# A change to a kernel

A Trainium2 kernel in raw Bass. Each change is traced through the code before it is run; then its result is given, and at the end why.

## The inputs

From the reference program:

~~~python
D_MODEL = 1024
BATCH = 1
SEQ = 512
DEPTH = 1
DEC_BATCH = 8
DEC_SEQ = 1
PAST_LEN = 512
PAGE_SIZE = 128
SSD_HEADS = 16
SSD_HEAD_DIM = 64
SSD_WIDTH = SSD_HEADS * SSD_HEAD_DIM
SSD_GROUPS = 2
SSD_STATE = 128
SSD_CONV = 4
SSD_CONV_DIM = SSD_WIDTH + 2 * SSD_GROUPS * SSD_STATE
SSD_CHUNK = 128
SC_WIDTH = 512
SC_CONV = 3
SB_HEADS = 8
SB_HEAD_DIM = 64
SB_WIDTH = SB_HEADS * SB_HEAD_DIM
SB_BLOCK = 128
SB_BIAS_INIT = -6.0
N_BRANCHES = 3
D_FF = 2816
EPS = 1e-6
IN_SPLITS = (N_BRANCHES * D_MODEL, SSD_WIDTH, SSD_CONV_DIM, SSD_HEADS,
             SC_WIDTH, SC_WIDTH, SC_WIDTH, SB_WIDTH, SB_WIDTH, SB_WIDTH)
IN_COLS = sum(IN_SPLITS)
kernel_name = "hybrid_ssd_shortconv_stickbreaking_macaron_step"
~~~

The reference program's inputs, by name, type and shape:

~~~text
x_prompt: float32 [1, 512, 1024]
x_sample: float32 [8, 1, 1024]
cache_sb_k: float32 [1, 40, 128, 8, 64]
cache_sb_v: float32 [1, 40, 128, 8, 64]
page_table: int32 [8, 4]
state_ssd: float32 [1, 8, 16, 64, 128]
state_ssd_conv: float32 [1, 8, 3, 1536]
state_sc_conv: float32 [1, 8, 2, 512]
ffn1_norm: float32 [1, 1024]
ffn1_w_gate: float32 [1, 1024, 2816]
ffn1_w_up: float32 [1, 1024, 2816]
ffn1_w_down: float32 [1, 2816, 1024]
mix_norm: float32 [1, 1024]
w_in: float32 [1, 1024, 8720]
gate_bias: float32 [1, 3072]
ssd_conv_w: float32 [1, 4, 1536]
ssd_conv_b: float32 [1, 1536]
ssd_dt_bias: float32 [1, 16]
ssd_a_log: float32 [1, 16]
ssd_d: float32 [1, 16]
ssd_norm: float32 [1, 1024]
sc_conv_w: float32 [1, 3, 512]
sb_q_norm: float32 [1, 64]
sb_k_norm: float32 [1, 64]
sb_logit_bias: float32 [1, 8]
w_proj_a: float32 [1, 1024, 1024]
w_proj_b: float32 [1, 512, 1024]
w_proj_c: float32 [1, 512, 1024]
w_out: float32 [1, 1024, 1024]
ffn2_norm: float32 [1, 1024]
ffn2_w_gate: float32 [1, 1024, 2816]
ffn2_w_up: float32 [1, 1024, 2816]
ffn2_w_down: float32 [1, 2816, 1024]
~~~

## The kernel

This version passes the check below. Parts that the changes do not touch are left out, as marked.

~~~python
from contextlib import ExitStack
import concourse.bass as bass
from concourse import mybir
F32 = mybir.dt.float32
F32R = mybir.dt.float32r
I32 = mybir.dt.int32
ALU = mybir.AluOpType
ACT = mybir.ActivationFunctionType
AX_X = mybir.AxisListType.X
ds = bass.ds
P = 128
D = 1024
NP = 512
NS = 8
T = NP + NS
# ... lines 16 to 20 left out
HD = 64
SB_HEADS = 8
SB_T = SB_HEADS * HD // P
PAGES = 4
SSD_HEADS = 16
SSD_T = SSD_HEADS * HD // P
GROUPS = 2
GT = SSD_T // GROUPS
CH = NP // P
XBC_T = SSD_T + 2 * GROUPS
# ... lines 31 to 51 left out
SLOTS = 4
# ... lines 53 to 65 left out
SCORE_AT = [0, 512, 1024, 896]
SCORE_W = [512, 384, 256, 128]
SCORES = 1280
SCORE_PARTS = (slice(640, SCORES), slice(0, 640))
# ... lines 70 to 72 left out
        self.sem, self.n = sem, n
    def now(self, i, k=0):
        return self.n * i + (self.n + k + 1)
    def before(self, i, k=0):
# ... lines 77 to 79 left out
        self.eng, self.sem, self.n, self.step = eng, sem, 0, 0
# ... lines 81 to 89 left out
def build(nc, ins, outs):
    ctx = ExitStack()
    with ctx:
# ... lines 93 to 112 left out
        after = sb("after", [P, P])
# ... lines 114 to 121 left out
        sb_bias = sb("sb_bias", [P, SB_HEADS])
        ssd_cols = sb("ssd_cols", [P, 2, SSD_T])
# ... lines 124 to 126 left out
        table = sb("table", [1, NS * PAGES], I32)
        ps = ctx.enter_context(nc.psum_tensor("ps", [P, 8, 512], F32))
# ... lines 129 to 146 left out
        zs, yb, yc, xb, qdec, dt_t, la_t, end_branch = plan(
            0, ("zs", [P, SSD_T, T], F32), ("yb", [P, SC_T, T], F32), ("yc", [P, SB_T, T], F32),
            ("xb", [P, XBC_T, 3 + T], F32), ("qdec", [P, SB_T, NS], F32), ("dt_t", [SSD_HEADS, T], F32),
            ("la_t", [SSD_HEADS, T], F32))
        ysq, ysum, _ = plan(4 * T * (SSD_T + SB_T + SC_T), ("ysq", [P, 2, T], F32), ("ysum", [P, GROUPS, T], F32))
        qr, kr, vr, qh, kh, v_tok, zb, lg, spl, strict, spl_hi, spl_lo, _ = plan(
            end_branch, ("qr", [P, T], F32), ("kr", [P, T], F32), ("vr", [P, T], F32), ("qh", [P, T], F32),
            ("kh", [P, T], F32), ("v_tok", [P, CH, P], F32), ("zb", [P, 2, SCORES], F32),
            ("lg", [P, 2, SCORES], F32), ("spl", [P, 2, SCORES], F32), ("strict", [P, P], F32),
            ("spl_hi", [P, 2, SCORES], F32R), ("spl_lo", [P, 2, SCORES], F32R))
        pages, q_row, qb, zd, lgd, spd, end_sample = plan(
            end_branch, ("pages", [P, SLOTS, PAGES, 512], F32), ("q_row", [SB_T * NS, P], F32),
            ("qb", [P, SB_T, NS, P], F32), ("zd", [P, PAGES, NS, SB_HEADS], F32),
            ("lgd", [P, PAGES, NS, SB_HEADS], F32), ("spd", [P, PAGES, NS, SB_HEADS], F32))
        expand, own, own_v, token_rows, wd4, at_ = plan(
            end_sample - 4 * 3 * 256 - 4 * NS * 512, ("expand", [SSD_HEADS, SSD_T, P], F32),
            ("own", [P, SB_HEADS, HD], F32), ("own_v", [P, NS // SLOTS, SB_HEADS * HD], F32),
            ("token_rows", [P, SLOTS], F32), ("wd4", [P, PAGES, SLOTS * SB_HEADS], F32))
        assert at_ <= end_sample - 4 * 3 * 256
        (bt, ct, dt_tok, la_tok, cs_tok, to_end, ch_dec, cs_t, sprev, scprev, cdec, ctmp, dtda, dtda_t, xdd, bc_row,
         sel_1, _) = plan(
            end_sample, ("bt", [P, GROUPS, NP], F32), ("ct", [P, GROUPS, NP], F32),
# ... lines 169 to 172 left out
            ("ctmp", [P, XBC_T, NS], F32), ("dtda", [P, SSD_T, 2, NS], F32), ("dtda_t", [SSD_HEADS, 2, NS], F32),
            ("xdd", [P, SSD_T, NS], F32), ("bc_row", [2 * GROUPS * NS, P], F32),
            ("sel_1", [SSD_HEADS, P], F32R))
        (sctail, b_tok, cb, xd, xde, hin, gbuf, csc, state, stmp, outer, bb, cbb, ydec, scx, sel_0, end_ssd) = plan(
            end_branch, ("sctail", [P, SC_T, 2 + NS], F32), ("b_tok", [P, GROUPS, CH, P], F32), ("cb", [P, GROUPS, NP], F32),
            ("xd", [P, 2, CH, P], F32), ("xde", [P, CH, P], F32),
            ("hin", [P, CH + 1, P], F32), ("gbuf", [P, 2, NP], F32), ("csc", [P, 2, NP], F32),
# ... lines 180 to 185 left out
        def x_tile(t):
            return xb[:, t, 0:NP]
        x_kept = nc.dram_tensor("x_kept", (P, DT, T), F32, kind="Internal").ap()
        bc_kept = nc.dram_tensor("bc_kept", (2 * GROUPS * NS, P), F32, kind="Internal").ap()
# ... lines 190 to 242 left out
        w_ready = signal("w_ready", 2)
        pv_done = signal("pv_done", 2)
# ... lines 245 to 259 left out
        wd4_ready = signal("wd4_ready", 1)
# ... lines 261 to 263 left out
        pvd_done = signal("pvd_done", SLOTS)
# ... lines 265 to 292 left out
        hin_ready = signal("hin_ready", 2)
        hfin_written = [sem("hfin_written0"), sem("hfin_written1")]
        sel_ready = signal("sel_ready", 4)
        cs_spread = signal("cs_spread", 4)
        seg_ready = signal("seg_ready", 4)
        decay_ready = signal("decay_ready", 4)
        ecs_ready = signal("ecs_ready", 4)
        csc_ready = signal("csc_ready", 4)
        g_ready = signal("g_ready", 4)
        y_summed = signal("y_summed", 2)
        y_ready = signal("y_ready", 2)
# ... lines 304 to 387 left out
        def branches_stored(eng):
            for written in state_written:
                eng.wait_ge(written, 16 * SC_T)
            eng.wait_ge(hfin_written[0], 16 * SSD_T)
# ... lines 392 to 396 left out
        def _(sp):
# ... lines 398 to 432 left out
            def load_pages(cache, i, b):
                for p in range(PAGES):
                    page = sp.value_load(table[0:1, ds(i * (SLOTS * PAGES) + b * PAGES + p, 1)], min_val=0,
# ... lines 436 to 458 left out
            with sp.Fori(0, NS // SLOTS) as i:
                for b in range(SLOTS):
                    sp.wait_ge(pages_used.sem, pages_used.now(NS // SLOTS - 1, b))
                    sp.wait_ge(pvd_done.sem, pvd_done.before(i, b))
# ... lines 463 to 466 left out
            sp.wait_ge(pvd_done.sem, pvd_done.now(NS // SLOTS - 1, SLOTS - 1))
# ... lines 468 to 475 left out
            def load_bc(g, k):
                rows = bc_kept[(GROUPS * k + g) * NS:(GROUPS * k + g + 1) * NS, :]
                sp.dma_start((bb, cbb)[k][:, :, :].rearrange("p b n -> p (b n)"),
                             rows.rearrange("b n -> (b n)").partition_broadcast(P)).then_inc(bc_landed[k], 16)
# ... lines 480 to 489 left out
            sp.dma_start(outs["ssd_conv_p"], xb[:, :, NP:NP + 3]).then_inc(out_written, 16)
            sp.dma_start(outs["ssd_conv_s"][:, :, 2, :], xb[:, :, 3 + NP:3 + T]).then_inc(out_written, 16)
# ... lines 492 to 494 left out
            for t in range(SSD_T):
# ... lines 496 to 501 left out
                if t < SSD_T - 1:
                    load_state(t + 1)
                sp.wait_ge(hin_ready.sem, hin_ready.now(0, t))
# ... lines 505 to 528 left out
        def _(act):
# ... lines 530 to 546 left out
            def ffn_a(n, u_a, o_a):
                def turn(a, i):
                    for j in range(4):
                        m = j // 2
                        h = 2 * i + (2 * a + m)
                        u, o = u_a + 4 * a + j, o_a + 4 * a + j
                        round_unit(u + 1, 4 * i, DT)
                        if a == 0 and j == 0:
                            inverse_rms(2 * (n - 1))
                            act.preload_act_table(ACT.Silu)
                        wait_output(act, o, 4 * i)
                        if j % 2 == 0:
                            nc.scalar.activation(silu[:, :], silu[:, :], ACT.Silu).then_inc(silu_ready, 1)
                        else:
                            nc.scalar.activation(hid_hi[:, ds(h, 1), :], prod[:, :].unsqueeze(1), ACT.Copy
                                                 ).then_inc(hid_hi_ready, 1)
                turn(0, 0)
                with act.Fori(0, FT // 2 - 1) as i:
                    turn(1, i)
# ... lines 566 to 582 left out
            with act.Fori(0, SB_T) as t:
                link.loop(t, 2 + 2 * 2 * 2)
                up = 8 * t
                def rms_inverse(k, dst):
                    act.wait_ge(qk_summed.sem, qk_summed.now(t, k))
                    link(nc.scalar.activation(halves(dst), ps[:, 4 + 2 * k:6 + 2 * k, 0:HALF], ACT.Ln,
                                              bias=eps[:, 0:1], scale=1.0 / HD))
                    nc.scalar.activation(dst, dst, ACT.Exp, scale=-0.5).then_inc(qk_root.sem, 1)
                def softplus_log(e):
                    for n, part in enumerate(SCORE_PARTS):
                        act.wait_ge(z_biased.sem, z_biased.now(t, 2 * e + n))
                        link(nc.scalar.activation(lg[:, e, part], zb[:, e, part], ACT.Abs))
# ... lines 595 to 602 left out
                def weights(e):
                    act.wait_ge(tail_taken.sem, tail_taken.now(t, e))
                    nc.scalar.activation(zb[:, e, :], zb[:, e, :], ACT.Exp).then_inc(w_exped.sem, 1)
# ... lines 606 to 645 left out
            nc.scalar.activation(dtda_t[:, 1, :], la_t[:, NP:T], ACT.Exp).then_inc(prep_a, 1)
# ... lines 647 to 684 left out
            def decays(t, e):
# ... lines 686 to 690 left out
                last.then_inc(seg_ready.sem, 1)
                nc.scalar.activation(csc[:, e, :], ps[:, (6, 4)[e], :], ACT.Exp).then_inc(ecs_ready.sem, 1)
                act.wait_ge(seg_ready.sem, seg_ready.now(0, h))
                nc.scalar.activation(gbuf[:, e, :], gbuf[:, e, :], ACT.Exp, scale=-1.0).then_inc(decay_ready.sem, 1)
            with act.Fori(0, NS // SLOTS) as i:
                def silu_x(b):
                    act.wait_ge(conv_ready.sem, conv_ready.now(i, b))
                    nc.scalar.activation(xb[:, ds(SLOTS * i + b, 1), 0:NP], (sq, sumsq)[b % 2][:, 0:NP].unsqueeze(1),
# ... lines 699 to 708 left out
            def square_y(t):
                act.wait_ge(y_ready.sem, y_ready.now(0, t))
# ... lines 711 to 714 left out
            act.wait_ge(pvd_done.sem, pvd_done.now(NS // SLOTS - 1, SLOTS - 1))
# ... lines 716 to 718 left out
            for t in range(SSD_T):
# ... lines 720 to 722 left out
                if t < SSD_T - 1:
# ... lines 724 to 737 left out
                if t % 2:
                    for n in squares_of(t):
                        if n < SSD_T - 1:
# ... lines 741 to 747 left out
            square_y(SSD_T - 1)
# ... lines 749 to 785 left out
        def _(dve):
# ... lines 787 to 792 left out
            nc.vector.memset(blocks[0:HD, 0:HD], 1.0)
            nc.vector.memset(blocks[HD:P, HD:P], 1.0).then_inc(consts_set, 1)
# ... lines 795 to 804 left out
            def ffn_a(n, u_a, o_a):
                def turn(a, i):
                    for j in range(4):
                        m = j // 2
                        h = 2 * i + (2 * a + m)
                        u, o = u_a + 4 * a + j, o_a + 4 * a + j
                        rest_unit(u + 1, 4 * i, DT)
                        if a == 0 and j == 0:
                            dve.wait_ge(rstd_ready, 2 * n - 1)
                        if j % 2 == 0:
                            wait_unit(dve, u, 4 * i)
                            scaled(halves(silu[:, :]), o).then_inc(acc_read, 1)
                        else:
                            dve.wait_ge(silu_ready, h + (1 + (n - 1) * FT))
                            link(nc.vector.tensor_tensor(silu[:, :], silu[:, :], rstd[:, :], ALU.mult))
                            wait_unit(dve, u, 4 * i)
                            nc.vector.tensor_tensor(halves(prod[:, :]), acc(o), halves(silu[:, :]), ALU.mult
                                                    ).then_inc(acc_read, 1)
                            dve.wait_ge(hid_hi_ready, h + (1 + (n - 1) * FT))
                            nc.vector.tensor_tensor(hid_lo[:, ds(h, 1), :], prod[:, :].unsqueeze(1),
                                                    hid_hi[:, ds(h, 1), :].bitcast(F32), ALU.subtract
                                                    ).then_inc(hid_ready, 1)
                turn(0, 0)
                with dve.Fori(0, FT // 2 - 1) as i:
                    link.loop(i, 2)
                    turn(1, i)
# ... lines 831 to 855 left out
            link(nc.vector.tensor_scalar(qk_g[:, 0:1], qk_g[:, 0:1], HD ** -0.5, None, ALU.mult))
# ... lines 857 to 862 left out
            with dve.Fori(0, SB_T) as t:
# ... lines 864 to 873 left out
                def bias_z(e):
                    dve.wait_ge(scored.sem, scored.now(t, e))
                    for part in SCORE_PARTS:
                        nc.vector.tensor_scalar(zb[:, e, part], flat[:, 2048 + part.start:2048 + part.stop],
# ... lines 878 to 885 left out
                def softplus(e):
                    for n, part in enumerate(SCORE_PARTS):
                        dve.wait_ge(log_ready.sem, log_ready.now(t, 2 * e + n))
                        link(nc.vector.scalar_tensor_tensor(spl[:, e, part], zb[:, e, part], 0.0, lg[:, e, part],
# ... lines 890 to 895 left out
                    link(nc.vector.scalar_tensor_tensor(zb[:, e, :], zb[:, e, :], 0.0, lg[:, e, :], ALU.min,
                                                        ALU.subtract))
                def take_tail(e):
                    dve.wait_ge(tail_summed.sem, tail_summed.now(t, e))
                    nc.vector.tensor_tensor(zb[:, e, :], zb[:, e, :], flat[:, 2048:2048 + SCORES], ALU.subtract
                                            ).then_inc(tail_taken.sem, 1)
                def mask_weights(e):
                    dve.wait_ge(w_exped.sem, w_exped.now(t, e))
                    mask_diagonal(zb[:, e, :], 0)
                    mask_diagonal(zb[:, e, :], 1).then_inc(w_ready.sem, 1)
# ... lines 906 to 914 left out
                link(nc.vector.tensor_copy(qdec[:, ds(t, 1), :], qh[:, NP:T].unsqueeze(1)))
# ... lines 916 to 923 left out
                nc.vector.tensor_copy(v_tok[:, :, :], ps[:, 7, :].rearrange("p (c d) -> p c d", c=CH)
# ... lines 925 to 943 left out
                dve.wait_ge(pv_done.sem, pv_done.now(t, 1))
                nc.vector.tensor_copy(yc[:, ds(t, 1), 0:NP], ps[:, 7:8, :]).then_inc(yc_ready.sem, 1)
# ... lines 946 to 952 left out
            def conv(dst, t):
                link(nc.vector.tensor_scalar(dst, xb[:, t, 0:NP], conv_w[:, 0, t:t + 1], conv_w[:, 4, t:t + 1],
                                             ALU.mult, ALU.add))
                for k in range(1, 4):
                    last = nc.vector.scalar_tensor_tensor(dst, xb[:, t, k:k + NP], conv_w[:, k, t:t + 1], dst,
# ... lines 958 to 975 left out
            nc.vector.tensor_copy(dtda_t[:, 0, :], dt_t[:, NP:T])
# ... lines 977 to 980 left out
            for k in range(GROUPS):
                conv(bt[:, k, :], SSD_T + k).then_inc(bc_conved, 1)
# ... lines 983 to 985 left out
            with dve.Fori(0, NS // SLOTS) as i:
                for b in range(SLOTS):
                    pass_gate(G_PRE + b, SLOTS * i)
                    dve.wait_ge(kq_ready.sem, kq_ready.now(i, b))
                    nc.vector.tensor_reduce(zd[:, :, ds(SLOTS * i + b, 1), :].rearrange("p g o h -> p (g o) h"),
                                            pages[:, b, :, :].rearrange("p g (h d) -> p g h d", d=HD), AX_X, ALU.add
                                            ).then_inc(pages_used.sem, 1)
            dve.wait_ge(pages_used.sem, pages_used.now(NS // SLOTS - 1, SLOTS - 1))
            nc.vector.tensor_tensor(zd[:, :, :, :].rearrange("p g b h -> p (g b) h"),
                                    zd[:, :, :, :].rearrange("p g b h -> p (g b) h"),
                                    sb_bias[:, :].unsqueeze(1).broadcast_to([P, PAGES * NS, SB_HEADS]), ALU.add
# ... lines 997 to 1011 left out
            conv(ct[:, 0, :], SSD_T + GROUPS).then_inc(bc_conved, 1)
            take_gate(U_GATE + G0_PREP, O_GATE + G0_PREP, G0_PREP)
            dve.wait_ge(taild_ready, 1)
            nc.vector.tensor_tensor(zd[:, :, :, :], zd[:, :, :, :],
                                    ps[:, 6, 0:PAGES * NS * SB_HEADS].rearrange("p (g b h) -> p g b h", g=PAGES, b=NS),
                                    ALU.subtract).then_inc(wd_raw, 1)
            rest_unit(U_GATE + G0_PREP + 2, 0, DT)
            conv(ct[:, 1, :], SSD_T + GROUPS + 1).then_inc(bc_conved, 1)
            take_gate(U_GATE + G0_PREP + 1, O_GATE + G0_PREP + 1, G0_PREP + 1)
            dve.wait_ge(prep_p, 3)
            link(nc.vector.tensor_copy(cs_t[:, 0:NP], ps[0:R, 4, :]))
            link(nc.vector.tensor_copy(cs_hi[:, 0:NP], cs_t[:, 0:NP]))
            nc.vector.tensor_tensor(cs_lo[:, 0:NP], cs_t[:, 0:NP], cs_hi[:, 0:NP].bitcast(F32), ALU.subtract
                                    ).then_inc(prep_d, 1)
            nc.vector.tensor_copy(dtda[:, :, :, :], ps[:, 5, 0:SSD_T * 2 * NS].rearrange(
                "p (t k b) -> p t k b", t=SSD_T, k=2)).then_inc(prep_d, 1)
            dve.wait_ge(cdec_ready, 1)
            dve.wait_ge(prep_d, 7)
            nc.vector.tensor_tensor(xdd[:, :, :], cdec[:, 0:SSD_T, :], dtda[:, :, 0, :], ALU.mult).then_inc(xdd_ready, 1)
            dve.wait_ge(bc_turned, 1)
            nc.vector.tensor_copy(bc_row[:, :], ps[0:2 * GROUPS * NS, 6, 0:P]).then_inc(bc_row_ready, 1)
            with dve.Fori(0, NS // SLOTS) as i:
                link.loop(i, 3 * SLOTS)
                dve.wait_ge(wd_ready, 1)
                nc.vector.tensor_copy(wd4[:, :, :].rearrange("p g (b h) -> p g b h", b=SLOTS),
                                      zd[:, :, ds(SLOTS * i, SLOTS), :]).then_inc(wd4_ready.sem, 1)
                for b in range(SLOTS):
# ... lines 1039 to 1041 left out
                    conved = (sq, sumsq)[b % 2][:, 0:NP].unsqueeze(1)
# ... lines 1043 to 1046 left out
                    link(nc.vector.tensor_scalar(conved, xb[:, t, 0:NP], conv_w[:, 0, t], conv_w[:, 4, t], ALU.mult,
                                                 ALU.add))
                    for k in range(1, 4):
                        tap_ = nc.vector.scalar_tensor_tensor(conved, xb[:, t, k:k + NP], conv_w[:, k, t], conved,
# ... lines 1051 to 1056 left out
                dve.wait_ge(pvd_done.sem, pvd_done.now(i, SLOTS - 1))
# ... lines 1058 to 1062 left out
            dve.wait_ge(pvd_done.sem, pvd_done.now(NS // SLOTS - 1, SLOTS - 1))
# ... lines 1064 to 1076 left out
            nc.vector.tensor_copy(yc[:, :, NP:T].rearrange("p t (i b) -> p t i b", i=NS // SLOTS),
# ... lines 1078 to 1081 left out
            dve.wait_ge(zs_ready, SSD_T)
# ... lines 1083 to 1085 left out
            def tile_xd(t):
                dve.wait_ge(xs_turned.sem, xs_turned.now(0, t))
                nc.vector.tensor_tensor(xd[:, t % 2, :, :].rearrange("p c (h d) -> p c h d", h=2),
                                        ps[:, 4, :].rearrange("p (c h d) -> p c h d", c=CH, h=2),
                                        dt_tok[:, :, 2 * t:2 * t + 2].unsqueeze(3).broadcast_to([P, CH, 2, HD]),
                                        ALU.mult).then_inc(xd_ready.sem, 1)
            def tile_states(t):
# ... lines 1093 to 1096 left out
                for c in range(1, CH):
                    link(last)
                    for e in range(2):
                        cols = slice(HD * e, HD * e + HD)
                        last = nc.vector.scalar_tensor_tensor(
                            hin[:, c + 1, cols], hin[:, c, cols], ch_dec[:, c, 2 * t + e:2 * t + e + 1],
                            ps[:, 5, P * c + HD * e:P * c + HD * e + HD], ALU.mult, ALU.add)
                last.then_inc(hin_ready.sem, 1)
            def head_g(t, e):
                dve.wait_ge(decay_ready.sem, decay_ready.now(0, 2 * t + e))
                nc.vector.tensor_tensor(gbuf[:, e, :], gbuf[:, e, :], cb[:, t // GT, :], ALU.mult
                                        ).then_inc(g_ready.sem, 1)
            def tile_y(t):
# ... lines 1110 to 1112 left out
                nc.vector.tensor_tensor(zs[:, t, 0:NP], zs[:, t, 0:NP], x_t, ALU.mult).then_inc(y_ready.sem, 1)
            def sample_y(t):
# ... lines 1115 to 1118 left out
                nc.vector.tensor_tensor(zs[:, t, NP:T], zs[:, t, NP:T], ydec[:, :], ALU.mult
# ... lines 1120 to 1133 left out
            def sc_conv(it):
                nc.vector.tensor_copy(sctail[:, it, :], scx[:, NP:2 + T]).then_inc(sc_tail_copied, 1)
                link(nc.vector.tensor_scalar(prod[:, 0:NP], scx[:, 0:NP], sc_w[:, 0, it:it + 1], None, ALU.mult))
                for n in range(1, 3):
                    link(nc.vector.scalar_tensor_tensor(prod[:, 0:NP], scx[:, n:n + NP], sc_w[:, n, it:it + 1],
                                                        prod[:, 0:NP], ALU.mult, ALU.add))
                link(nc.vector.tensor_scalar(prod[:, NP:T], scx[:, 2 + NP:2 + T], sc_w[:, 2, it:it + 1], None,
                                             ALU.mult))
                for n in range(2):
                    link(nc.vector.scalar_tensor_tensor(prod[:, NP:T], scprev[:, it, n, :],
                                                        sc_w[:, n, it:it + 1], prod[:, NP:T], ALU.mult, ALU.add))
                link(nc.vector.tensor_tensor(prod[:, :], prod[:, :], rstd[:, :], ALU.mult))
            for t in range(SSD_T):
# ... lines 1147 to 1168 left out
            tile_y(SSD_T - 1)
# ... lines 1170 to 1177 left out
            sample_y(SSD_T - 1)
# ... lines 1179 to 1230 left out
        def _(pool):
# ... lines 1232 to 1265 left out
            for src, k in ((sprev[:, :, 1, :], 1), (sprev[:, :, 2, :], 2), (xb[:, :, 3 + NP:3 + T], 3)):
# ... lines 1267 to 1270 left out
            with pool.Fori(0, NS // SLOTS) as i:
                for b in range(SLOTS):
# ... lines 1273 to 1275 left out
                    nc.gpsimd.tensor_tensor(tiles, tiles, query.unsqueeze(1).broadcast_to([P, PAGES, SB_T, P]),
# ... lines 1277 to 1280 left out
            link(nc.gpsimd.affine_select(out=e2, in_=e2, compare_op=ALU.is_ge, fill=0.0, base=0,
                                         pattern=[[1, SSD_T * P]], channel_multiplier=-HD))
            nc.gpsimd.affine_select(out=e2, in_=e2, compare_op=ALU.is_ge, fill=0.0, base=HD - 1,
                                    pattern=[[-1, SSD_T * P]], channel_multiplier=HD).then_inc(expand_set, 1)
            link(nc.gpsimd.memset(own[:, :, :], 0.0))
            link(nc.gpsimd.memset(token_rows[:, :], 0.0))
            for b in range(SLOTS):
                rows = slice(32 * b, 32 * b + 32)
                nc.gpsimd.affine_select(out=own[rows, :, :], in_=own[rows, :, :], compare_op=ALU.not_equal, fill=1.0,
                                        base=-SB_HEADS * b, pattern=[[-1, SB_HEADS], [0, HD]], channel_multiplier=1)
                last = nc.gpsimd.memset(token_rows[rows, b:b + 1], 1.0)
# ... lines 1292 to 1302 left out
            pool.wait_ge(pvd_done.sem, pvd_done.now(NS // SLOTS - 1, SLOTS - 1))
# ... lines 1304 to 1318 left out
            for t in range(SSD_T):
                pool.wait_ge(xd_ready.sem, xd_ready.now(0, t))
                pool.wait_ge(states_ready.sem, states_ready.now(0, t - 1))
                nc.gpsimd.tensor_tensor(xde[:, :, :].rearrange("p c (h d) -> p c h d", h=2),
                                        xd[:, t % 2, :, :].rearrange("p c (h d) -> p c h d", h=2),
                                        to_end[:, :, 2 * t:2 * t + 2].unsqueeze(3).broadcast_to([P, CH, 2, HD]),
                                        ALU.mult).then_inc(xde_ready.sem, 1)
                for e in range(2):
                    pool.wait_ge(ecs_ready.sem, ecs_ready.now(0, 2 * t + e))
                    nc.gpsimd.tensor_tensor(csc[:, e, :], csc[:, e, :], ct[:, t // GT, :], ALU.mult
                                            ).then_inc(csc_ready.sem, 1)
# ... lines 1330 to 1342 left out
                if t == SSD_T - 1:
# ... lines 1344 to 1347 left out
            def load_back(n):
                c = n // 2 if n < 2 * DT else n - 2 * DT
                g = (1 + n % 2) * DT + c if n < 2 * DT else c
                slot = n % GATE_SLOTS
                if n >= GATE_SLOTS:
                    wait_output(pool, O_MERGE + n - GATE_SLOTS)
                pool.dma_start(gates[:, slot, :], gates_kept[:, g, :]).then_inc(gate_landed[slot], 16)
            assert GATE_SLOTS <= SC_T
            pool.wait_ge(y_split, 1)
            gates_stored(pool, GATES - G_POST)
            for n in range(GATE_SLOTS):
                load_back(n)
            gates_stored(pool, GATES)
            for n in range(GATE_SLOTS, GATES):
                load_back(n)
            pool.wait_ge(y_split, 4)
            add_squares(2)
        @block.tensor
        def _(pe):
            def stats(n):
                pe.wait_ge(sumsq_ready, DT * (n + 1))
                for h in range(2):
                    mm = nc.tensor.matmul(ps[:, 4 + h, 0:HALF], ones[:, :], sumsq[:, h * HALF:(h + 1) * HALF],
                                          start=True, stop=True)
                mm.then_inc(stats_ready, 1)
            def ffn(n, u_a, o_a, u_b, o_b):
                for j in range(4):
                    multiply_unit(u_a + j, 0, o_a + j, 0, DT, xg,
                                  ready=(lambda k: (xg_ready, 2 * (n - 1) * DT + k + 1)) if j == 0 else None)
                    if j == 0:
                        stats(2 * (n - 1))
                with pe.Fori(0, FT // 2 - 1) as i:
                    for j in range(4):
                        multiply_unit(u_a + 4 + j, 4 * i, o_a + 4 + j, 4 * i, DT, xg)
                with pe.Fori(0, 2) as i:
                    for j in range(12):
                        k0, kt = DOWN_K[j % 3]
                        multiply_unit(u_b + j, 12 * i, o_b + j // 3, 4 * i, kt,
                                      lambda k: (hid_hi[:, k0 + k, :], hid_lo[:, k0 + k, :]), j % 3 == 0, j % 3 == 2,
                                      ready=(lambda k: (hid_ready, (n - 1) * FT + k0 + k + 1)) if j < 3 else None)
            pe.wait_ge(consts_set, CONSTS)
            pe.wait_ge(sums_rounded, 2)
            ffn(1, U_FFN1A, O_FFN1A, U_FFN1B, O_FFN1B)
            multiply_unit(U_DT, 0, O_DT, 0, DT, xg, ready=lambda k: (xg_ready, DT + k + 1))
            stats(1)
            with pe.Fori(0, SB_T) as t:
                def unit(j, begin=0, end=DT):
                    multiply_unit(U_ATT + j, 8 * t, O_ATT + j, 8 * t, DT, xg, span=(begin, end))
                def head_sums(k, src):
                    pe.wait_ge(qk_squared.sem, qk_squared.now(t, k))
                    if k == 0:
                        pe.wait_ge(tail_taken.sem, tail_taken.before(t, 1))
                    else:
                        pe.wait_ge(yc_ready.sem, yc_ready.before(t))
                    for h in range(2):
                        mm = nc.tensor.matmul(ps[:, 4 + 2 * k + h, 0:HALF], blocks[:, :],
                                              src[:, h * HALF:(h + 1) * HALF], start=True, stop=True)
                    mm.then_inc(qk_summed.sem, 1)
                def scores(e):
                    pe.wait_ge(qk_normed.sem, qk_normed.now(t, 1))
                    if e:
                        pe.wait_ge(tail_taken.sem, tail_taken.now(t, 0))
                    rows = slice(HD * e, HD * e + HD)
                    for j in range(CH):
                        mm = nc.tensor.matmul(flat[:, 2048 + SCORE_AT[j]:2048 + SCORE_AT[j] + SCORE_W[j]],
                                              kh[rows, P * j:P * j + P], qh[rows, P * j:NP], start=True, stop=True)
                    mm.then_inc(scored.sem, 1)
                def tails(e):
                    for j in reversed(range(CH)):
                        if j in (3, 1):
                            pe.wait_ge(sp_ready.sem, sp_ready.now(t, 2 * e + (j == 1)))
                        at = SCORE_AT[j]
                        for n, part in enumerate((spl_hi, spl_lo)):
                            mm = nc.tensor.matmul(flat[:, 2048 + at:2048 + at + SCORE_W[j]], after_r[:, :],
                                                  part[:, e, at:at + SCORE_W[j]], start=n == 0,
                                                  stop=j == CH - 1 and n == 1)
                        for later in range(j + 1, CH):
                            skip = P * (later - j)
                            for n, part in enumerate((spl_hi, spl_lo)):
                                mm = nc.tensor.matmul(flat[:, 2048 + at + skip:2048 + at + SCORE_W[j]], ones_r[:, :],
# ... lines 1428 to 1442 stand in the diff
                unit(2)
                head_sums(1, prod)
                unit(3)
                scores(0)
                unit(4)
                wait_output(pe, O_ATT + 2, 8 * t)
                pe.wait_ge(qk_root.sem, qk_root.now(t, 1))
                for c in range(CH):
                    mm = nc.tensor.transpose(ps[:, 7, P * c:P * c + P], vr[:, P * c:P * c + P], ident[:, :])
                mm.then_inc(v_turned.sem, 1)
                unit(5, end=4)
                tails(0)
# ... lines 1455 to 1465 stand in the diff
                                ).then_inc(q_turned, 1)
            for g in range(G_PRE):
                gate(g)
            with pe.Fori(0, NS // SLOTS) as i:
                for b in range(SLOTS):
                    gate(G_PRE + b, SLOTS * i)
            R = SSD_HEADS
            pe.wait_ge(prep_d, 3)
            for c in range(CH):
                for bank, src in ((4, dt_t), (5, la_t)):
                    mm = nc.tensor.transpose(ps[:, bank, R * c:R * c + R], src[:, P * c:P * c + P], ident[0:R, 0:R])
            mm.then_inc(prep_p, 1)
            gate(G0_PREP)
            pe.wait_ge(prep_d, 4)
            lt = la_tok[:, :, :].rearrange("p c h -> p (c h)")
            nc.tensor.matmul(ps[:, 4, 0:CH * R], upto[:, :], lt, start=True, stop=True)
            nc.tensor.matmul(ps[:, 7, 0:CH * R], ones[:, :], lt, start=True, stop=True).then_inc(prep_p, 1)
            pe.wait_ge(spd_ready, 1)
            W8 = NS * SB_HEADS
            for g in range(PAGES):
                for later in range(g, PAGES):
                    mm = nc.tensor.matmul(ps[:, 6, W8 * g:W8 * g + W8], (after if later == g else ones)[:, :],
                                          spd[:, later, :, :].rearrange("p b h -> p (b h)"), start=later == g,
                                          stop=later == PAGES - 1)
            mm.then_inc(taild_ready, 1)
            gate(G0_PREP + 1)
            pe.wait_ge(cdec_ready, 1)
            pe.wait_ge(wd_raw, 1)
            nc.tensor.transpose(ps[0:2 * GROUPS * NS, 6, 0:P], cdec[:, SSD_T:XBC_T, :].rearrange("p t b -> p (t b)"),
                                ident[:, :]).then_inc(bc_turned, 1)
            pe.wait_ge(prep_d, 5)
            for c in range(CH):
                nc.tensor.transpose(ps[0:R, 4, P * c:P * c + P], cs_tok[:, c, :], ident[:, :])
            pe.wait_ge(expand_set, 1)
            pe.wait_ge(prep_a, 4)
            for t in range(SSD_T):
                mm = nc.tensor.matmul(ps[:, 5, 2 * NS * t:2 * NS * t + 2 * NS], expand[:, t, :],
                                      dtda_t[:, :, :].rearrange("p k b -> p (k b)"), start=True, stop=True)
            mm.then_inc(prep_p, 1)
            pe.wait_ge(wd_ready, 1)
            pe.wait_ge(prep_a, 6)
# ... lines 1507 to 1519 stand in the diff
            for g in range(GROUPS):
                for c in range(CH):
                    mm = nc.tensor.transpose(ps[:, 4 + g, P * c:P * c + P], bt[:, g, P * c:P * c + P], ident[:, :])
                mm.then_inc(b_turned, 1)
            def score_bc(g):
                for c in range(CH):
                    cols = slice(P * c, P * c + P)
                    mm = nc.tensor.matmul(ps[:, 6 + g, cols], bt[:, g, cols], ct[:, g, cols], start=True, stop=True)
                mm.then_inc(cb_made, 1)
            score_bc(0)
            pe.wait_ge(own_v_ready, NS // SLOTS)
            score_bc(1)
            pe.wait_ge(b_tok_ready, GROUPS)
            for i in range(NS // SLOTS):
                for t in range(SB_T):
                    mm = nc.tensor.matmul(ps[:, 5, SLOTS * (SB_T * i + t):SLOTS * (SB_T * i + t + 1)],
                                          own_v[:, i, P * t:P * t + P], token_rows[:, :], start=True, stop=True)
            mm.then_inc(v_summed, 1)
            pe.wait_ge(cb_ready, GROUPS)
            def spread(t, e):
                pe.wait_ge(sel_ready.sem, sel_ready.now(0, 2 * t + e))
                for n, part in enumerate((cs_hi, cs_lo)):
                    mm = nc.tensor.matmul(ps[:, (6, 4)[e], :], heads_sel[e][:, :], part[:, 0:NP], start=n == 0,
                                          stop=n == 1)
                mm.then_inc(cs_spread.sem, 1)
# ... lines 1545 to 1552 stand in the diff
            turn(0)
            spread(0, 0)
            for t in range(SSD_T):
                u, o = U_SSD + 3 * (t // 2), O_SSD + 3 * (t // 2)
                j = t % 2
                multiply_unit(u + j, 0, o + j, 0, DT, xg, span=(0, 2))
                pe.wait_ge(xd_ready.sem, xd_ready.now(0, t))
                spread(t, 1)
                pe.wait_ge(xde_ready.sem, xde_ready.now(0, t))
                pe.wait_ge(hin_ready.sem, hin_ready.now(0, t - 1))
                if t == 0:
                    pe.wait_ge(yc_sampled, 1)
                for c in range(CH):
                    mm = nc.tensor.matmul(ps[:, 5, P * c:P * c + P], b_tok[:, t // GT, c, :], xde[:, c, :], start=True,
                                          stop=True)
                mm.then_inc(states_ready.sem, 1)
# ... lines 1569 to 1589 stand in the diff
            pe.wait_ge(ysum_ready, SSD_T)
            for g in range(GROUPS):
                for h in range(2):
                    mm = nc.tensor.matmul(ps[:, 4 + 2 * g + h, 0:HALF], ones[:, :],
                                          ysum[:, g, h * HALF:(h + 1) * HALF], start=True, stop=True)
                mm.then_inc(ysum_spread, 1)
            with pe.Fori(0, DT // 2) as i:
                for c in range(2):
                    u, o = U_MERGE + c, O_MERGE + 2 * c
                    r = u % SPLITS
                    pe.wait_ge(unit_split, STAGES + u + 1 + 2 * i)
                    for n in range(2):
                        pe.wait_ge(y_split, n + 1)
                        pe.wait_ge(acc_read, o + n + 1 + 4 * i)
                        for k in range(4):
                            for m, (wt, v) in enumerate(((w_hi, y_hi), (w_hi, y_lo), (w_lo, y_hi))):
                                for h in range(2):
                                    mm = nc.tensor.matmul(acc(o + n)[:, h, :], wt[:, r, 4 * n + k, :],
                                                          v[:, 8 + 4 * n + k, h * HALF:(h + 1) * HALF],
                                                          start=k == 0 and m == 0, stop=k == 3 and m == 2)
                        mm.then_inc((b_done, unit_done)[n], 1)
            with pe.Fori(0, DT // 2) as i:
                for c in range(2):
                    multiply_unit(U_MERGE_A + c, 2 * i, O_MERGE_A + c, 2 * i, DT,
                                  lambda k: (y_hi[:, k, :], y_lo[:, k, :]), ready=lambda k: (y_split, 3 + k // GT))
            with pe.Fori(0, 2) as i:
                for j in range(4):
                    multiply_unit(U_OUT + j, 4 * i, O_OUT + j, 4 * i, DT, lambda k: (m_hi[:, k, :], m_lo[:, k, :]),
                                  ready=(lambda k: (m_ready, k + 1)) if j == 0 else None)
            ffn(2, U_FFN2A, O_FFN2A, U_FFN2B, O_FFN2B)
def kernel(**inputs):
    import numpy as np
    import concourse.bacc as bacc
    from concourse.bass_utils import run_bass_kernel_spmd as run
    a = {k: np.asarray(v) for k, v in inputs.items()}
    def cols(v):
        return v.reshape(-1, P).T
    def flat(parts):
        return np.ascontiguousarray(np.stack(parts, 1))
    tok = np.concatenate([a["x_prompt"].reshape(-1, D), a["x_sample"].reshape(-1, D)], 0)
    laid = {
        "x_t": np.ascontiguousarray(tok.T.reshape(DT, P, T).transpose(1, 0, 2)),
        "norms": flat([cols(a["ffn1_norm"]), cols(a["mix_norm"]), cols(a["ffn2_norm"])]),
        "gate_b": np.ascontiguousarray(cols(a["gate_bias"])),
        "conv_w": flat([cols(a["ssd_conv_w"][0, k]) for k in range(4)] + [cols(a["ssd_conv_b"])]),
        "sc_w": flat([cols(a["sc_conv_w"][0, k]) for k in range(3)]),
        "qk_g": np.ascontiguousarray(np.stack([np.tile(a["sb_q_norm"][0], 2), np.tile(a["sb_k_norm"][0], 2)], 1)),
        "ssd_cols": flat([cols(np.repeat(a["ssd_d"][0], HD)), cols(a["ssd_norm"])]),
        "ssd_rows": np.ascontiguousarray(np.stack([a["ssd_dt_bias"][0], a["ssd_a_log"][0]], 1)),
        "table": a["page_table"].reshape(1, -1),
        "sb_bias": a["sb_logit_bias"].reshape(-1),
        "ssd_prev": np.ascontiguousarray(a["state_ssd_conv"][0].reshape(NS, 3, XBC_T, P).transpose(3, 2, 1, 0)),
        "sc_prev": np.ascontiguousarray(a["state_sc_conv"][0].reshape(NS, 2, SC_T, P).transpose(3, 2, 1, 0)),
    }
    laid["w_proj_bc"] = np.concatenate([a["w_proj_b"], a["w_proj_c"]], 1)
    for name in ("cache_sb_k", "cache_sb_v", "state_ssd", "ffn1_w_gate", "ffn1_w_up", "ffn1_w_down", "w_in",
                 "w_proj_a", "w_out", "ffn2_w_gate", "ffn2_w_up", "ffn2_w_down"):
        laid[name] = a[name]
    shapes = {"y_t": (P, DT, T), "k_t": (P, SB_T, T), "v_t": (P, SB_T, T), "ssd_p": (P, SSD_T * P),
              "ssd_s": (1, NS, SSD_HEADS, HD, P), "ssd_conv_p": (P, XBC_T, 3), "ssd_conv_s": (P, XBC_T, 3, NS),
              "sc_conv_p": (P, SC_T, 2), "sc_conv_s": (P, SC_T, 2, NS)}
    nc = bacc.Bacc("TRN2", target_bir_lowering=False, num_devices=1)
    ins = {k: nc.dram_tensor("in_" + k, v.shape, mybir.dt.from_np(v.dtype), kind="ExternalInput").ap()
           for k, v in laid.items()}
    outs = {k: nc.dram_tensor("out_" + k, s, F32, kind="ExternalOutput").ap() for k, s in shapes.items()}
    build(nc, ins, outs)
    r = run(nc, [{"in_" + k: v for k, v in laid.items()}], core_ids=[0]).results[0]
    def tokens(name):
        v = r["out_" + name].transpose(2, 1, 0).reshape(T, -1)
        return v[:NP], v[NP:]
    (yp, ys), (kp, ks), (vp, vs) = tokens("y_t"), tokens("k_t"), tokens("v_t")
    return (yp.reshape(1, NP, D), ys.reshape(NS, 1, D),
            kp.reshape(1, 1, NP, SB_HEADS, HD), vp.reshape(1, 1, NP, SB_HEADS, HD),
            ks.reshape(1, NS, 1, SB_HEADS, HD), vs.reshape(1, NS, 1, SB_HEADS, HD),
            r["out_ssd_p"].T.reshape(1, 1, SSD_HEADS, HD, P), r["out_ssd_s"],
            r["out_ssd_conv_p"].transpose(2, 1, 0).reshape(1, 1, 3, XBC_T * P),
            r["out_ssd_conv_s"].transpose(3, 2, 1, 0).reshape(1, NS, 3, XBC_T * P),
            r["out_sc_conv_p"].transpose(2, 1, 0).reshape(1, 1, 2, SC_T * P),
            r["out_sc_conv_s"].transpose(3, 2, 1, 0).reshape(1, NS, 2, SC_T * P))
~~~

## The check

Each version is built for the chip and then run in the instruction-level simulator with its race detector on. The run must end, and the outputs must be finite and agree with the reference within bounds. A version can fail by a data race, a semaphore race, a deadlock, NaN or inf, wrong values, a read of memory that it has not written, or a refusal by the build. The simulator fills memory that was never written with NaN and refuses most reads of bytes that still belong to an earlier tile.

## Change 1, to the kernel above

~~~diff
--- before.py
+++ after.py
@@ -1428,15 +1428,18 @@
                                                       part[:, e, SCORE_AT[later]:SCORE_AT[later] + SCORE_W[later]],
                                                       start=False, stop=later == CH - 1 and n == 1)
                     mm.then_inc(tail_summed.sem, 1)
-                def values(e):
-                    pe.wait_ge(w_ready.sem, w_ready.now(t, e))
+                def values():
                     pe.wait_ge(v_tok_ready.sem, v_tok_ready.now(t))
-                    cols = slice(HD * e, HD * e + HD)
+                    for e in range(2):
+                        pe.wait_ge(w_ready.sem, w_ready.now(t, e))
                     for j in range(CH):
-                        mm = nc.tensor.matmul(ps[cols, 7, P * j:NP], v_tok[:, j, cols],
-                                              zb[:, e, SCORE_AT[j]:SCORE_AT[j] + SCORE_W[j]],
-                                              start=j == 0, stop=j == CH - 1)
-                    mm.then_inc(pv_done.sem, 1)
+                        for e in range(2):
+                            cols = slice(HD * e, HD * e + HD)
+                            mm = nc.tensor.matmul(ps[cols, 7, P * j:NP], v_tok[:, j, cols],
+                                                  zb[:, e, SCORE_AT[j]:SCORE_AT[j] + SCORE_W[j]],
+                                                  start=j == 0, stop=j == CH - 1)
+                            if j == CH - 1:
+                                mm.then_inc(pv_done.sem, 1)
                 unit(0)
                 unit(1)
                 head_sums(0, sq)
@@ -1455,11 +1458,10 @@
                 unit(5, begin=4)
                 scores(1)
                 unit(6)
-                values(0)
                 unit(7, end=2)
                 tails(1)
                 unit(7, begin=2)
-                values(1)
+                values()
             def gate(g, step=0, first=(U_GATE, O_GATE)):
                 multiply_unit(first[0] + g, step, first[1] + g, step, DT, xg)
             nc.tensor.transpose(ps[0:SB_T * NS, 4, 0:P], qdec[:, :, :].rearrange("p t b -> p (t b)"), ident[:, :]
@@ -1507,13 +1509,16 @@
             with pe.Fori(0, NS // SLOTS) as i:
                 for b in range(SLOTS):
                     gate(G0_V + b, SLOTS * i)
+                pe.wait_ge(wd4_ready.sem, wd4_ready.now(i))
+                for b in range(SLOTS):
                     pe.wait_ge(page_landed[b], 64 * i + 64 * (NS // SLOTS + 1))
-                    pe.wait_ge(wd4_ready.sem, wd4_ready.now(i))
-                    rows = slice(4 * SB_HEADS * b, 4 * SB_HEADS * (b + 1))
-                    for g in range(PAGES):
+                for g in range(PAGES):
+                    for b in range(SLOTS):
+                        rows = slice(4 * SB_HEADS * b, 4 * SB_HEADS * (b + 1))
                         mm = nc.tensor.matmul(ps[rows, 7, :], wd4[:, g, :],
                                               pages[:, b, g, :], start=g == 0, stop=g == PAGES - 1)
-                    mm.then_inc(pvd_done.sem, 1)
+                        if g == PAGES - 1:
+                            mm.then_inc(pvd_done.sem, 1)
             pe.wait_ge(bc_silued, 4)
             pe.wait_ge(prep_d, 7)
             pe.wait_ge(bc_row_ready, 1)
@@ -1545,8 +1550,8 @@
             def turn(t):
                 pe.wait_ge(xs_ready.sem, xs_ready.now(t // SLOTS, t % SLOTS))
                 if t:
-                    pe.wait_ge(g_ready.sem, g_ready.now(0, 2 * t - 1))
-                    pe.wait_ge(csc_ready.sem, csc_ready.now(0, 2 * t - 1))
+                    pe.wait_ge(seg_ready.sem, seg_ready.now(0, 2 * t - 1))
+                    pe.wait_ge(ecs_ready.sem, ecs_ready.now(0, 2 * t - 1))
                 for c in range(CH):
                     mm = nc.tensor.transpose(ps[:, 4, P * c:P * c + P], x_tile(t)[:, P * c:P * c + P], ident[:, :])
                 mm.then_inc(xs_turned.sem, 1)
@@ -1569,21 +1574,23 @@
                 multiply_unit(u + j, 0, o + j, 0, DT, xg, span=(2, DT))
                 if t % 2:
                     multiply_unit(u + 2, 0, o + 2, 0, DT, xg)
+                if t < SSD_T - 1:
+                    turn(t + 1)
+                    spread(t + 1, 0)
                 for e in range(2):
                     pe.wait_ge(g_ready.sem, g_ready.now(0, 2 * t + e))
                     pe.wait_ge(csc_ready.sem, csc_ready.now(0, 2 * t + e))
-                    if e == 0:
-                        pe.wait_ge(hin_ready.sem, hin_ready.now(0, t))
-                        pe.wait_ge(y_ready.sem, y_ready.now(0, t - 1))
-                    rows = slice(HD * e, HD * e + HD)
-                    for c in range(CH):
-                        cols = slice(P * c, P * c + P)
+                pe.wait_ge(hin_ready.sem, hin_ready.now(0, t))
+                pe.wait_ge(y_ready.sem, y_ready.now(0, t - 1))
+                for c in range(CH):
+                    cols = slice(P * c, P * c + P)
+                    for e in range(2):
+                        rows = slice(HD * e, HD * e + HD)
                         nc.tensor.matmul(ps[rows, 7, cols], xd[:, t % 2, c, rows], gbuf[:, e, cols], start=True, stop=False)
+                    for e in range(2):
+                        rows = slice(HD * e, HD * e + HD)
                         mm = nc.tensor.matmul(ps[rows, 7, cols], hin[:, c, rows], csc[:, e, cols], start=False,
                                               stop=True)
-                    if e == 0 and t < SSD_T - 1:
-                        turn(t + 1)
-                        spread(t + 1, 0)
                 mm.then_inc(y_summed.sem, 1)
             for g in range(GATES - G_POST, GATES):
                 gate(g, first=(U_POST - (GATES - G_POST), O_POST - (GATES - G_POST)))
~~~

### Trace

1. Hunks in order.
 - `values(e)` becomes `values()`: bank 7, `v_tok`, `zb`, `w_ready`, `v_tok_ready`, `pv_done`; matmuls alternate e for each j.
 - The `values(0)` call before `unit(7, end=2)` goes; one `values()` stands after `unit(7, begin=2)`.
 - Sample loop: four gates first, one `wd4_ready` wait, four `page_landed` waits, then g outer and b inner into `ps[rows, 7, :]`, with `pvd_done` at g = 3.
 - `turn`: waits on `g_ready`/`csc_ready` at 2t-1 become `seg_ready`/`ecs_ready` at 2t-1, before bank 4 is overwritten.
 - SSD tail: `turn(t + 1)` and `spread(t + 1, 0)` move ahead of all y matmuls of tile t; these go c outer, e inner, in bank 7. They read `xd`, `gbuf`, `hin` and `csc`.

2. `values()` accumulation. For j=0, e=0 writes partitions 0-63 of columns 0-511 with start, and e=1 writes partitions 64-127 with start. j=1 adds to columns 128-511, and j=3 to 384-511. Does the second start clear the first head's bits? The Trainium skill's PSUM page makes the cleared region one bank times the 32-partition quadrants written. Quadrants 0-1 and 2-3 are disjoint, so both sums survive. These are column tiles, which may share a bank, and not row tiles, since K is 128 in both.

3. Bank 7 and `zb` around the later call. `v_tok_ready.now(t)` stands before the first write of bank 7, so the transposed V has been copied out. `head_sums(1)` of t+1 waits `yc_ready.before`, which follows the DVE's `pv_done.now(t, 1)`. The increments come at j=3, e=0 then e=1, so the second still means both heads are complete. The DVE's next `bias_z(0)` follows that wait in its own program. `tails(1)` writes banks 4-6 (flat 2048 to 3327), not bank 7. It depends on `sp_ready`, and no printed line makes that depend on head 0's `pv_done`. Some DVE lines between are left out.

4. Sample loop, i=0. The thresholds are `page_landed[b]` = 0+192 for each slot. SP's loads for i=0 wait on `pages_used.now(1, b)` and `pvd_done.before(0, b)`, neither of which needs an i=0 pvd matmul. All four slots can therefore land before the first matmul, and the joint wait forms no cycle. For i=1 the threshold is 256; slot b refills after the i=0 increment for b, and all four of those arrive. Gates before `wd4_ready` are also harmless: the DVE copies `wd4` before entering its b loop.

5. Sample accumulation. Slot b writes partitions 32b to 32b+31, one quadrant each. At g=0 four starts clear four different quadrants; g=1..3 add. `pvd_done` rises in b order 0,1,2,3, the same order as before. For i=1, `wd4_ready.now(1)` follows the DVE's `pvd_done.now(0, 3)` wait at the end of its trip, so `wd4` is not overwritten under the PE. Whatever the omitted lines after that wait do with bank 7 remains on the same side of the `wd4` copy. Closed on the printed lines.

6. New waits in `turn`. Bank 4 carries `spread(t, 1)`, read by ACT in `decays` for e=1. The printed csc line, `nc.scalar.activation(csc[:, e, :], ps[:, (6, 4)[e], :], ACT.Exp).then_inc(ecs_ready.sem, 1)`, is the last such PSUM read; the reads into `gbuf` end at `seg_ready`. `head_g` and the Pool multiply touch SBUF only. So for t+1=1 the wait at index 1 covers bank 4. It also covers bank 6: index 1 of `ecs_ready` comes after index 0, and `spread(1, 0)` then overwrites it safely.

7. `xd` parity. `turn(t+1)` lets the DVE write `xd[:, (t+1) % 2]`. Its old readers are the y matmuls of t-1, issued before this `turn`, and matmuls complete in program order. The Pool's read of it for t-1 ended before `xde_ready` of t-1, which PE awaited. No overlap.

8. y accumulation. For c=0: start on rows 0-63, start on rows 64-127, then two non-start additions to the same columns. Quadrants are disjoint and each group closes before c=1 clears its bank bits. The values are sound.

9. `gbuf` and `csc` reuse: what keeps ACT from writing head 0 of t+1 while PE still reads head 0 of t? Both have two slots, indexed by e alone. Old order for t=0: e=0 matmuls reading `gbuf[:, 0]` and `csc[:, 0]`, then `turn(1)`, then `spread(1, 0)` with `mm.then_inc(cs_spread.sem, 1)`. In-order completion made the spread's increment stand for "head 0 reads finished".

10. New order for t=0: `turn(1)`, `spread(1, 0)`, then waits for g/csc index 1, `hin_ready` and `y_ready`, then all reads. `cs_spread` index 2 can now fire before a single read of `gbuf[:, 0]`. `decays(1, 0)` consumes bank 6 into `gbuf[:, 0, :]` and `csc[:, 0, :]`, and the DVE and Pool multiplies for index 2 rewrite them too. For t=3, index 8 plays the same part; t=7 issues no next spread.

11. Could another wait close it? `seg_ready` and `ecs_ready` are awaited by PE and order ACT's past reads only. The `sel_ready` wait concerns the selector. One event that would free the slots is `y_summed` at t (or `y_ready` after it). The printed part of `decays` waits on `seg_ready` alone, after the first write; its opening lines and ACT's call site are left out. `square_y` does wait `y_ready`, but its printed use is grouped under `if t % 2`, so it need not precede every `decays(t + 1, 0)`. In the old ordering no such wait was needed for head 0. Head 1 is still protected: `spread(t+1, 1)` follows the y matmuls of t.

12. Weighing. The accumulations, banks 4, 6 and 7, and the sample loop hold. The moved `spread(t + 1, 0)` removes the printed ordering between the PE's reads of head 0's `gbuf`/`csc` and their next writers. Values might also be spoilt, but the detector would report the unordered access first. Unseen ACT lines are the only thing that could overturn this. The forecast is a data race in SBUF, first at t=0 against t=1.

Verdict before the run: it fails with a data race (chance of passing: 14 in 100).

### Result

The version failed with a data race.

~~~text
RaceCondition: Single-core race (core 0)
WRITE(gbuf_113) without proper synchronization with prior op READ(gbuf_113) which is PE instruction #6225, but this WRITE is only synchronized with PE instructions through #6224.
Prior Instruction I-7704 :  PE Matmult wait:S[y_ready]>=2 out=[dt.float32@ps_set+3584:[[4096, 64], [1, 128]]] in=[dt.float32@gbuf_113_set:[[1024, 128], [1, 128]], dt.float32@xd_110_set:[[1024, 128], [1, 64]]] start_tensor_calc=True stop_tensor_calc=False tile_size=(128, 64) tile_position=(0, 0) 
Current Instruction I-2321 : ACT Activation wait:S[cs_spread]>=7 out=[dt.float32@gbuf_113_set:[[1024, 128], [1, 128]]] in=[dt.float32@ps_set+3072:[[4096, 128], [1, 128]], dt.float32@cs_tok_94_set+2:[[64, 128], [1, 1]], -1, 0] func=ActivationFunctionType.Relu 
~~~

## Trying a fix

Step 10 found it: `cs_spread>=7` is index 2, `decays(1, 0)`; PE #6225, after #6224 of `spread(1, 0)`, reads `gbuf[:, 0]` for t=0. The spread's increment must again follow the y matmuls. Moving that call alone avoids guessing at ACT's left-out lines and protects `csc` too.

~~~diff
--- before.py
+++ after.py
@@ -1577,5 +1577,4 @@
                 if t < SSD_T - 1:
                     turn(t + 1)
-                    spread(t + 1, 0)
                 for e in range(2):
                     pe.wait_ge(g_ready.sem, g_ready.now(0, 2 * t + e))
@@ -1593,4 +1592,6 @@
                                               stop=True)
                 mm.then_inc(y_summed.sem, 1)
+                if t < SSD_T - 1:
+                    spread(t + 1, 0)
             for g in range(GATES - G_POST, GATES):
                 gate(g, first=(U_POST - (GATES - G_POST), O_POST - (GATES - G_POST)))
~~~

`cs_spread` for head 0 of t+1 now completes after every read of `gbuf` and `csc` for t, so ACT, DVE and Pool rewrite them safely. `turn(t + 1)` stays early and the heads stay interleaved. The new risk is a cycle if a left-out line needs that spread before head 1 of t is ready; the signal order makes this unlikely. A second fault hidden behind the first remains possible, but a pass is expected. Chance of passing: 87 in 100.

The patched version passed the check.

The pass confirms that holding `spread(t + 1, 0)` behind the y matmuls cures the reported fault; the patched version was not run on a chip. It gives up issuing that spread ahead of tile t's y matmuls, while `turn(t + 1)` stays early and the heads stay interleaved. No run tested the `values()`, sample or `turn` hunks alone, so none of them is proven separately. The printed lines show no second place to mend.

## Why change 1 failed

The rule, from the message and the code: of PE's own work, an increment on a PE matmul orders only what was issued up to it. Before the change the e = 0 matmuls stood ahead of the spread, and the Trainium skill's TensorE page states that matmuls complete in program order, so the spread's increment covered them too.

A chip is exposed too: the skill's overview calls unsynchronised access by independent engines a real hazard, and tile 0 could read tile 1's factors. Not run on a chip.

The trace in hindsight. Steps 9 and 10 decided it, and the message confirms the pair that step 10 named. One step is false. Step 11 says of `square_y` that "its printed use is grouped under `if t % 2`"; the only printed call is `square_y(SSD_T - 1)`, after the loop, and any call inside is left out. Step 11 also leaned on the opening of `decays` and its call site, both left out; the message settles that its first write waits only far enough to cover #6224. The patched version keeps the interleaved accumulations, the joint page waits and the new `turn` waits, so the check accepts those together; their behaviour on a chip is not run.

To carry over. When an instruction that carries an increment moves ahead of reads on the same engine, list every buffer whose reuse that increment had released, not only the PSUM bank it writes.
